# A change to a kernel

A Trainium2 kernel in raw Bass. Each change is traced through the code before it is run; then its result is given, and at the end why.

## The inputs

From the reference program:

~~~python
D_MODEL = 1024
BATCH = 1
SEQ = 256
DEPTH = 2
MLA_HEADS = 8
MLA_Q_LORA = 512
MLA_KV_LORA = 256
MLA_NOPE = 128
MLA_ROPE = 64
MLA_V = 128
ROPE_THETA = 10000.0
DIFF_HEADS = 8
DIFF_HEAD_DIM = 64
D_FF_DENSE = 2816
N_EXPERTS = 8
TOP_K = 2
D_FF_EXPERT = 3584
Q_BLOCK = 128
EPS = 1e-6
N_DENSE = (DEPTH + 1) // 2
N_MOE = DEPTH // 2
W_CQ = MLA_Q_LORA
W_CKV = MLA_KV_LORA
W_KR = MLA_ROPE
W_DQ = DIFF_HEADS * 2 * DIFF_HEAD_DIM
W_DK = DIFF_HEADS * 2 * DIFF_HEAD_DIM
W_DV = DIFF_HEADS * 2 * DIFF_HEAD_DIM
D_IN = W_CQ + W_CKV + W_KR + W_DQ + W_DK + W_DV
MLA_OUT = MLA_HEADS * MLA_V
DIFF_OUT = DIFF_HEADS * 2 * DIFF_HEAD_DIM
kernel_name = "hybrid_mla_diffattn_gated_moe_encoder"
~~~

The reference program's inputs, by name, type and shape:

~~~text
x: float32 [1, 256, 1024]
positions: int32 [1, 256]
attn_norm_g: float32 [2, 1024]
w_in: float32 [2, 1024, 3904]
w_gate: float32 [2, 1024, 2048]
mla_q_norm_g: float32 [2, 512]
mla_kv_norm_g: float32 [2, 256]
mla_w_uq: float32 [2, 512, 1536]
mla_w_ukv: float32 [2, 256, 2048]
mla_qn_nope_g: float32 [2, 128]
mla_qn_rope_g: float32 [2, 64]
mla_kn_nope_g: float32 [2, 128]
mla_kn_rope_g: float32 [2, 64]
diff_qn_g: float32 [2, 64]
diff_kn_g: float32 [2, 64]
diff_lam_q1: float32 [2, 64]
diff_lam_k1: float32 [2, 64]
diff_lam_q2: float32 [2, 64]
diff_lam_k2: float32 [2, 64]
diff_subln_g: float32 [2, 128]
w_branch_a: float32 [2, 1024, 1024]
w_branch_b: float32 [2, 1024, 1024]
w_out: float32 [2, 1024, 1024]
ffn_norm_g: float32 [2, 1024]
dense_w_gate: float32 [1, 1024, 2816]
dense_w_up: float32 [1, 1024, 2816]
dense_w_down: float32 [1, 2816, 1024]
moe_w_router: float32 [1, 1024, 8]
moe_w_gate: float32 [1, 8, 1024, 3584]
moe_w_up: float32 [1, 8, 1024, 3584]
moe_w_down: float32 [1, 8, 3584, 1024]
~~~

## The kernel

This version passes the check below. Parts that the changes do not touch are left out, as marked.

~~~python
from contextlib import ExitStack
import numpy as np
import concourse.bass as bass
from concourse import mybir
F32 = mybir.dt.float32
F32R = mybir.dt.float32r
BF16 = mybir.dt.bfloat16
U32 = mybir.dt.uint32
I32 = mybir.dt.int32
ALU = mybir.AluOpType
ACT = mybir.ActivationFunctionType
AX = mybir.AxisListType
P = 128
T = 256
TT = T // P
D = 1024
DB = D // P
DEPTH = 2
HEADS = 8
QLB, KLB = 4, 2
ROPE = 64
HALF = ROPE // 2
# ... lines 23 to 25 left out
EXPERTS = 8
EXP_CHUNKS = 3584 // 512
CAP = P
MAX_ROUNDS = -(-T // CAP)
TWO_PI_HI, TWO_PI_MID = 6.28125, 0.0019350051879882812
TWO_PI_LO = float(2 * np.pi - 6.28125 - 0.0019350051879882812)
PI_IN = 3.1415925
ROUND = 12582912.0
LAMBDA_INIT = [0.8 - 0.6 * float(np.exp(-0.3 * l)) for l in range(DEPTH)]
def columns(*parts):
    at, n = {}, 0
    for name, width in parts:
# ... lines 38 to 47 stand in the diff
PIECES = dict(cq=(0, 3), kv=(1, 2), dq0=(4, 5), dk0=(6, 7), qr=(8,), v=(9,), qn0=(10,), kn=(11,),
              dv0=(12, 13), qn1=(14,), dq1=(15, 16), dv1=(17, 18), dk1=(19, 20), g0=(21, 22), g1=(23, 24), g2=(25, 26),
              g3=(27, 28), a0=(29, 30), a1=(31, 32), b0=(33, 34), b1=(35, 36), o=(37, 38, 39, 40))
# ... lines 51 to 58 left out
PRE = 2 * ATT_PIECES + len(DENSE)
PIECE = 2048
# ... lines 61 to 70 left out
CHUNKS = ("kv", "cq", "dq0", "dk0", "qr", "qn0", "kn0", "kn1", "qn1", "dq1", "dk1")
# ... lines 72 to 77 left out
BANKS = ("proj0", "proj1", "proj2", "score0", "score1", "trans0", "trans1", "ctx")
def bank_table():
    jobs, used = {}, {b: 0 for b in BANKS}
    def put(l, bank, *names):
        for name in names:
            jobs[l, name] = (bank, used[bank])
            used[bank] += 1
    def turns(l, which):
        put(l, "trans0", which + "0")
        put(l, "score0", which + "1")
        put(l, "trans0", which + "2")
        put(l, "score1", which + "3")
    for l in range(DEPTH):
# ... lines 91 to 96 stand in the diff
        put(l, "score1", "dq0.1", "v0.1", "v1.1", "kn0.1")
        for h in range(HEADS):
            put(l, f"score{h % 2}", f"S{h}")
        for d in range(HEADS):
            put(l, "score0", f"E{d}.0")
            put(l, "score1", f"E{d}.1")
# ... lines 103 to 140 left out
JOBS, MOE_START = bank_table()
# ... lines 142 to 146 left out
def along(k, rnd, per_rnd, e=0, per_e=0):
    v = k
    for reg, per in ((rnd, per_rnd), (e, per_e)):
        v = v + reg * per if isinstance(reg, int) else reg * per + v
    return v
def first_round(rnd):
    return isinstance(rnd, int) and rnd == 0
def gran(k, rnd, e=0):
    return along(k, rnd, GRANS, e, PER_EXPERT)
def step_no(c, rnd, e=0):
    return along(c, rnd, EXPERTS * EXP_CHUNKS, e, EXP_CHUNKS)
def step_use(name, s, rnd, e=0):
# ... lines 159 to 172 stand in the diff
        def place(name, shape, at, dt=F32):
            return nc.alloc_sbuf_tensor_at(name, [P] + shape, dt, offset=at)
        top = [SBUF_AT]
        def keep(name, shape, dt=F32):
            t = place(name, shape, top[0], dt)
            n = 4
            for s in shape:
                n *= s
# ... lines 181 to 187 stand in the diff
        eps = keep("eps", [1])
        mx, nmx, sums, rcp = (keep(n, [12]) for n in ("mx", "nmx", "sums", "rcp"))
        ss, ms, ry, rq = (keep(n, [STAT_COLS]) for n in ("ss", "ms", "ry", "rq"))
        ssx, msx, epsx, rsx, rqx = (keep(n, [2 * DEPTH, TT]) for n in ("ssx", "msx", "epsx", "rsx", "rqx"))
        rt = keep("rt", [6, TT, EXPERTS])
        sc1 = keep("sc1", [8, TT])
        back = keep("back", [5, 2, TT])
        back_at = keep("back_at", [2, TT], U32)
# ... lines 196 to 201 left out
        w_next, w_now = keep("w_next", [1]), keep("w_now", [1])
        idx = keep("idx", [1], U32)
        selb = keep("selb", [TT * EXPERTS], BF16)
        x_tok = keep("x_tok", [TT, D])
# ... lines 206 to 209 left out
        base = top[0]
        K = 1024
# ... lines 212 to 223 left out
        gates = place("gates", [TT, 2 * D], base + 44 * K)
        qrT = place("qrT", [HEADS // 2, T], base + 60 * K)
        v_mla = place("v_mla", [TT, D], base + 64 * K)
        ob = place("ob", [TT, D], base + 64 * K)
        hT_hi, hT_lo = (place(n, [DB, T], base + at * K, F32R) for n, at in (("hT_hi", 72), ("hT_lo", 80)))
        obT_hi, obT_lo = (place(n, [DB, T], base + at * K, F32R) for n, at in (("obT_hi", 72), ("obT_lo", 80)))
        oaT_hi, oaT_lo = (place(n, [DB, T], base + at * K, F32R) for n, at in (("oaT_hi", 88), ("oaT_lo", 96)))
# ... lines 231 to 236 stand in the diff
        rspare = place("rspare", [512], base + 109 * K + 512)
        junk = place("junk", [D], base + 109 * K + 512, BF16)
        lamv = place("lamv", [DEPTH, 4, 64], base + 44 * K)
# ... lines 240 to 243 left out
        ang, revs = (place(n, [TT, HALF], base + at * K) for n, at in (("ang", 52), ("revs", 53)))
# ... lines 245 to 253 left out
        grow = place("grow", [D], base + 32 * K)
        y_sent = place("y_sent", [D], base + 32 * K)
        y_hi = place("y_hi", [D], base + 32 * K, F32R)
        he_hi, he_lo = (place(n, [DB, CAP], base + at * K, F32R) for n, at in (("he_hi", 84), ("he_lo", 88)))
        hidT_hi, hidT_lo = (place(n, [4, CAP], base + at * K, F32R) for n, at in (("hidT_hi", 92), ("hidT_lo", 94)))
        hidT_end = [place(n, [4, CAP], base + at * K, F32R) for n, at in (("hidT_end_hi", 84), ("hidT_end_lo", 86))]
# ... lines 260 to 265 stand in the diff
        y_lo = place("y_lo", [D], base + 108 * K, F32R)
        zeros = place("zeros", [D], base + 108 * K)
        junk_r = place("junk_r", [D], base + 84 * K, BF16)
        ps = {b: ctx.enter_context(nc.psum_tensor(f"ps_{b}", [P, 2 * T], F32)) for b in BANKS}
        full = {b: sem(f"{b}_full") for b in BANKS}
        free = {b: sem(f"{b}_free") for b in BANKS}
# ... lines 272 to 276 left out
        piece_lo = sem("piece_lo")
        hi_used = sem("hi_used")
        piece_used = sem("piece_used")
# ... lines 280 to 286 stand in the diff
        angle_ready = sem("angle_ready")
        sin_ready = sem("sin_ready")
        lam_dot = sem("lam_dot")
# ... lines 290 to 342 left out
        y_hi_ready = sem("y_hi_ready")
# ... lines 344 to 353 left out
        gran_done = sem("gran_done")
# ... lines 355 to 359 left out
        y_ready = sem("y_ready")
# ... lines 361 to 374 left out
        def zbuf_before(l, name):
# ... lines 376 to 378 left out
            before = CHUNKS[i % len(CHUNKS)]
            return JOBS[i // len(CHUNKS), "KR" if before == "kv" else before + "b"]
        def table(which, k, t, n, half=slice(0, ROPE)):
            ap = tabs[:, which, k, t, half]
            return ap.unsqueeze(1).broadcast_to((P, n, ap.shape[-1]))
# ... lines 384 to 387 left out
        def x_count(l, which):
            return {(0, 0): 0, (0, 1): 4, (1, 0): 8, (1, 1): 12}[l, which]
# ... lines 390 to 398 stand in the diff
                if g >= RAW:
# ... lines 400 to 407 stand in the diff
            for dst, src in ((lamv[:], lam_vecs), (posr[:], pos_row), (posc[:], pos_col)):
                sp.dma_start(dst, src).then_inc(pos_in, 16)
# ... lines 410 to 412 left out
            sp.wait_ge(piece_used, at + 32)
            sp.dma_start(grow[:], ffn_row).then_inc(row_in, 16)
            sp.dma_start(wr[:], w_router).then_inc(row_in, 16)
            def fill(n, src):
                sp.dma_start(w_raw[n], src).then_inc(gran_full[n], 16)
            freed = [at + 32] * 4 + [at + 36, at + 37, at + 38] + [at + 40] * 4 + [at + 39, at + 40, at + 41]
            for n in range(WS):
                sp.wait_ge(piece_used, freed[n])
                fill(n, w_exp[n])
            sp.wait_ge(htok_ready, TT)
            sp.dma_start(h_rows.rearrange("(t p) d -> p t d", p=P), htok[:]).then_inc(rows_stored, 16)
            def one(arr, i):
                return arr[bass.ds(i, 1)].rearrange("a p n -> p (a n)")
            def refill(i, rnd):
                for n in range(WS):
                    sp.wait_ge(gran_done, along(n + 1 - WS, rnd, GRANS, i, WS))
# ... lines 429 to 431 left out
            sp.wait_ge(rounds_ready, 1)
            n = sp.value_load(nrnd[0:1, 0:1], min_val=1, max_val=MAX_ROUNDS)
            with sp.If(n > 1):
# ... lines 435 to 437 left out
                for half in range(2):
                    for t in range(TT):
                        sp.wait_ge(rows_out[t][half], MAX_ROUNDS)
            for half in range(2):
                for t in range(TT):
                    cols = slice(half * 512, (half + 1) * 512)
                    sp.wait_ge(rows_out[t][half], 1)
                    sp.dma_start(out[t * P:(t + 1) * P, cols], x_tok[:, t, cols]).then_inc(out_sent, 16)
            sp.wait_ge(out_sent, TT * 2 * 16)
        @block.tensor
        def _(pe):
            owed = []
            def release(sem_):
                owed.append(sem_)
# ... lines 452 to 457 left out
            def take(bank, n):
                pe.wait_ge(free[bank], n + 1)
                return ps[bank]
            def open_(l, name):
                return take(*JOBS[l, name])
            def mm(o, lhsT, rhs, k, n):
                m = nc.tensor.matmul(o, lhsT, rhs, start=(k == 0), stop=(k == n - 1))
                if k < n - 1:
                    pay(m)
                return m
            def three(o, x_h, x_l, w_h, w_l, first, last):
                m = nc.tensor.matmul(o, x_h, w_h, start=first, stop=False)
                pay(m)
                m2 = nc.tensor.matmul(o, x_l, w_h, start=False, stop=False)
                return m2, nc.tensor.matmul(o, x_h, w_l, start=False, stop=last)
            def product(l, job, g, t, x, k0, nk, w, c0=0, pitch=None, first=False, last=False, ends=False):
                bank, n = JOBS[l, job]
                o = take(bank, n) if first else ps[bank]
                x_h, x_l = x
# ... lines 477 to 483 left out
                if last:
                    m.then_inc(full[bank], 1)
# ... lines 486 to 491 left out
            def turn(l, job, srcs):
# ... lines 493 to 495 left out
                    m = nc.tensor.transpose(o[:, b * P:(b + 1) * P], src, c_("ident"))
                    if b < len(srcs) - 1:
                        pay(m)
                m.then_inc(full[bank], 1)
            def warm(l, job, n):
                bank, k = JOBS[l, job]
                o = take(bank, k)
                for i in range(n):
                    m = nc.tensor.transpose(o[:, 0:P], c_("ident"), c_("ident"))
# ... lines 505 to 510 stand in the diff
                if l == 0 and name == "x":
                    pe.wait_ge(x_in[min(j, 2)], 16)
# ... lines 513 to 516 left out
                turn(l, f"{name}{j}", blocks_of(x_tok, (2 * j, 2 * j + 1)))
# ... lines 518 to 527 left out
            def attention(l):
# ... lines 529 to 535 left out
                def first_piece():
                    for part, ready in enumerate((first_lo, piece_lo)):
                        pe.wait_ge(ready, 1)
                        pe.wait_ge(h_ready, 2 * part + 2)
                        for t in range(TT):
                            product(l, f"cq.{t}", at, t, h, 2 * part, 2, 512, 2 * part * 512, first=part == 0,
                                    ends=part == 1 and t == TT - 1)
# ... lines 543 to 559 left out
                def pair_scores(u):
# ... lines 561 to 567 left out
                    for q in range(TT):
                        for v, o, r in pair:
                            m = mm(o[:, q * T:(q + 1) * T], qrT[r, v // 2, q * P:(q + 1) * P], krT[r, :], TT + q, 4)
                            if q == TT - 1:
                                m.then_inc(full[JOBS[l, f"S{v}"][0]], 1)
                def scores(u):
                    d = u - HEADS
                    pe.wait_ge(operand, nth(OPERANDS, l, f"dk{d // 4}b"))
                    for c in range(2):
                        bank, _ = JOBS[l, f"E{d}.{c}"]
# ... lines 578 to 581 left out
                        m.then_inc(full[bank], 1)
# ... lines 583 to 590 left out
                def weigh(u):
                    pe.wait_ge(probT_ready, l * 2 * HEADS + u + 1)
                    o = open_(l, f"C{u}")
                    if u < HEADS:
                        pe.wait_ge(value, nth(VALUES, l, f"v{u // 4}.1"))
                        for k in range(TT):
                            m = mm(o[:, 0:T], blk(v_mla[:, k], u), probT[:, u % 2, k], k, TT)
                    else:
                        d = u - HEADS
                        pe.wait_ge(value, nth(VALUES, l, f"dv{d // 4}.1"))
                        for q in range(TT):
                            for k in range(TT):
                                m = mm(o[:, q * P:(q + 1) * P], probT[:, u % 2, k, q * P:(q + 1) * P],
                                       blk(v_diff[:, k], d), k, TT)
# ... lines 605 to 611 stand in the diff
                    proj("cq", 0, 0)
                    turn_x(l, "x", 2)
                    turn_x(l, "x", 3)
# ... lines 615 to 708 left out
                def out_(part, c, t):
# ... lines 710 to 712 left out
                    product(l, f"o{c}.{t}", g, t, mgT, 4 * part, 4, 512, first=part == 0, last=part == 1,
                            ends=t == TT - 1)
# ... lines 715 to 729 left out
            def dense(l):
                def in_(m, c, part, t):
# ... lines 732 to 734 left out
                    if c < FF_CHUNKS - 1:
                        product(l, f"ff{m}{c}.{t}", g, t, h, 4 * part, 4, 512, first=part == 0, last=part == 1,
                                ends=t == TT - 1)
# ... lines 738 to 787 left out
            def route(l):
# ... lines 789 to 801 left out
                m.then_inc(full["trans1"], 1)
# ... lines 803 to 806 left out
                E = EXPERTS
# ... lines 808 to 810 left out
                mm(o[:, 2 * E:4 * E], ranks[:, 1], selb[:, 0:2 * E], 0, 1).then_inc(full["proj2"], 1)
            def gather(bank_value):
                pe.wait_ge(rows_gained, 1)
                pe.wait_ge(gather_ready, 1)
                for half, bank in enumerate(("ctx", "trans1")):
# ... lines 816 to 820 left out
                    m.then_inc(full[bank], 1)
            def turn_rows(number, bank_value):
                pe.wait_ge(herow_in, number)
                for half, bank in enumerate(("ctx", "trans1")):
# ... lines 825 to 827 left out
                        m = nc.tensor.transpose(o[:, b * CAP:(b + 1) * CAP], herow[:, c:c + P], c_("ident"))
                    m.then_inc(full[bank], 1)
            def slot_columns(ready, value):
                pe.wait_ge(weights_ready, ready)
                o = take("proj2", value)
                for t in range(TT):
                    m = mm(o[:, 0:2], G[:, t], pair[:, t], t, TT)
                m.then_inc(full["proj2"], 1)
            def scatter_matrix(value):
                o = take("proj2", value)
                for t in range(TT):
                    m = nc.tensor.transpose(o[:, t * P:(t + 1) * P], G[:, t], c_("ident"))
# ... lines 840 to 847 stand in the diff
                    m = nc.tensor.matmul(o, a_hi, w_h, start=first, stop=False)
                    if owed:
                        m.then_inc(owed.pop(0), 1)
                    nc.tensor.matmul(o, a_lo, w_h, start=False, stop=False)
                    return nc.tensor.matmul(o, a_hi, w_l, start=False, stop=last)
                def granule(k, e):
                    pe.wait_ge(gran_lo, gran(k + 1, rnd, e))
                    return w_hi[k % HS][:], w_low[k % WS]
                def project(m_, s, e):
                    o = take(f"proj{m_}", step_use(f"proj{m_}", s, rnd, e))
                    for half in range(2):
                        if m_ == 0 and s % EXP_CHUNKS == 0:
                            pe.wait_ge(he_ready, along(2 * (s // EXP_CHUNKS) + half + 1, rnd, 2 * EXPERTS, e, 2))
                        h, lo_ = granule(first_gran(s) + 2 * m_ + half, e)
# ... lines 862 to 865 left out
                        if half == 0:
                            m.then_inc(gran_done, 1)
                    m.then_inc(full[f"proj{m_}"], 1)
# ... lines 869 to 871 left out
                def turn(s, e):
                    pe.wait_ge(hid_ready, step_use("hid", s + 1, rnd, e))
                    o = take("trans0", step_use("trans0", s, rnd, e))
                    for f in range(4):
                        m = nc.tensor.transpose(o[:, f * CAP:(f + 1) * CAP], hid_e[:, f * P:(f + 1) * P], c_("ident"))
                        if owed and f < 3:
                            m.then_inc(owed.pop(0), 1)
                    m.then_inc(full["trans0"], 1)
                def down(s, k0, e):
                    c = s % EXP_CHUNKS
                    if c == 0:
                        for b in range(2):
# ... lines 884 to 889 stand in the diff
                            turn(s + 1, e)
                        order = [(k, b) for k in range(2) for b in range(2)]
                        if half and c == EXP_CHUNKS - 1:
                            order = [(k, b) for b in range(2) for k in range(2)]
                        for k, b in order:
                            f = half * 2 + k
                            at_ = slice(k * D + b * 512, k * D + (b + 1) * 512)
                            m = three(ps[f"score{b}"][:], x_h[:, f], x_l[:, f], h[:, at_], lo_[:, at_],
                                      c == 0 and f == 0, c == EXP_CHUNKS - 1 and f == 3)
                            if c == EXP_CHUNKS - 1 and f == 3:
                                m.then_inc(full[f"score{b}"], 1)
                        if half == 0 or c < EXP_CHUNKS - 1:
                            m.then_inc(gran_done, 1)
# ... lines 903 to 930 left out
                for s in range(2, EXP_CHUNKS):
                    step(s, last)
                    if s == 3:
                        scatter_matrix(bank_use("proj2", EXPERTS, rnd))
                down(EXP_CHUNKS - 1, first_gran(EXP_CHUNKS), last)
# ... lines 936 to 944 stand in the diff
                if l % 2 == 0:
                    dense(l)
# ... lines 947 to 956 left out
        def _(act):
            def fresh(bank, n):
                act.wait_ge(full[bank], n + 1)
                return ps[bank]
            def of(l, name):
                return fresh(*JOBS[l, name])
            def gave(l, name):
                act.drain().then_inc(free[JOBS[l, name][0]], 1)
# ... lines 965 to 990 left out
            def row_squares(l, which):
                if (l, which) == (0, 0):
                    for part in range(3):
                        act.wait_ge(x_in[part], 16)
# ... lines 995 to 1002 left out
                roots(rsx[:, n], [(ssx[:, n], rsx[:, n], D, eps[:, 0:1])]).then_inc(xs_ready, 1)
            def sums_of(l, *names):
                parts = []
# ... lines 1006 to 1019 left out
                roots(ry[:, STAT[names[0]][0]:STAT[names[-1]][1]], parts).then_inc(squared, 1)
# ... lines 1021 to 1027 left out
            def roots_of(l, name):
# ... lines 1029 to 1032 left out
                parts = []
# ... lines 1034 to 1037 left out
                roots(ry[:, a:b], parts).then_inc(squared, 1)
# ... lines 1039 to 1313 left out
            def scatter_matrix(value):
                o = fresh("proj2", value)
                A(S[:], o[:, 0:T], ACT.Copy).then_inc(scatter_ready, 1)
                act.drain().then_inc(free["proj2"], 1)
            def experts(rnd):
                def high(k, e):
                    n = k % WS
                    act.wait_ge(gran_full[n], along((k // WS + 1) * 16, rnd, GRANS // WS * 16, e, PER_EXPERT // WS * 16))
                    if k >= HS or not first_round(rnd):
                        act.wait_ge(gran_done, gran(k + 1 - HS, rnd, e))
                    A(w_hi[k % HS][:], w_raw[n], ACT.Copy).then_inc(gran_hi, 1)
                def silu_of_gate(s, e):
                    o = fresh("proj0", step_use("proj0", s, rnd, e))
                    act.wait_ge(hid_ready, step_use("hid", s, rnd, e))
                    A(silu_e[:], o[:], ACT.Silu).then_inc(silu_ready, 1)
                    act.drain().then_inc(free["proj0"], 1)
                def turned(s, e):
                    o = fresh("trans0", step_use("trans0", s, rnd, e))
                    x_h = hidT_end[0] if isinstance(e, int) and e and s == EXP_CHUNKS - 1 else hidT_hi
# ... lines 1333 to 1343 stand in the diff
                    if s:
                        high(down0, e)
                    if s == EXP_CHUNKS + 1:
# ... lines 1347 to 1368 left out
                if first_round(rnd):
                    act.wait_ge(rsx_ready, 2 * DEPTH)
# ... lines 1371 to 1379 left out
                for s in range(2, EXP_CHUNKS):
                    step(s, last, s < EXP_CHUNKS - 1)
                    if s == 3:
                        scatter_matrix(bank_use("proj2", EXPERTS, rnd))
                turned(EXP_CHUNKS - 1, last)
# ... lines 1385 to 1394 stand in the diff
                    dense(l)
                else:
                    act.preload_act_table_set(exp_ln)
                    route(l)
            act.preload_act_table(ACT.Silu)
            act.wait_ge(full["trans1"], MOE_START["trans1"])
            act.wait_ge(full["proj2"], MOE_START["proj2"])
# ... lines 1402 to 1408 left out
        def _(dve):
            V = nc.vector
            def fresh(bank, n):
                dve.wait_ge(full[bank], n + 1)
                return ps[bank]
            def of(l, name):
                return fresh(*JOBS[l, name])
            def gave(l, name):
                dve.drain().then_inc(free[JOBS[l, name][0]], 1)
# ... lines 1418 to 1421 left out
            def lo(g):
# ... lines 1423 to 1426 left out
                V.tensor_tensor(low[g % RAW][:, 0:w], raw[g % RAW][:, 0:w], high[g % HIGH][:, 0:w].bitcast(F32),
                                ALU.subtract).then_inc(piece_lo, 1)
# ... lines 1429 to 1432 left out
            def turned_x(l, name, j):
# ... lines 1434 to 1436 left out
                for b in range(2):
                    k = 2 * j + b
                    V.scalar_tensor_tensor(hT_lo[:, k], o[:, b * T:(b + 1) * T],
                                           g_(l, "ffn" if which else "attn", k), hT_hi[:, k].bitcast(F32),
                                           ALU.mult, ALU.subtract).then_inc(h_ready, 1)
# ... lines 1442 to 1513 left out
            def turned_lat(l, job, at, n):
                o = of(l, job)
                dve.wait_ge(lat_hi_ready, l * (KLB + QLB) + at + n)
                for b in range(n):
                    i = at + b
                    gain = g_(l, "kv_lat", i) if i < KLB else g_(l, "q_lat", i - KLB)
                    V.scalar_tensor_tensor(lat_lo[:, i], o[:, b * T:(b + 1) * T], gain, lat_hi[:, i].bitcast(F32),
                                           ALU.mult, ALU.subtract).then_inc(lat_ready, 1)
# ... lines 1522 to 1528 left out
                V.tensor_copy(pair[:, :, 1], c_("row_no"))
                for t in range(TT):
                    V.tensor_scalar(ang[:, t], c_("inv_freq"), poscf[:, t:t + 1], None, ALU.mult)
# ... lines 1532 to 1566 left out
            def attention(l):
                at = ATT_AT[l]
                def top(u):
# ... lines 1570 to 1578 left out
                    slope = c_("slope")[:, d:d + 1]
                    for c in range(2):
                        o = of(l, f"E{d}.{c}")
                        V.scalar_tensor_tensor(dprob[:, d % 2, c].rearrange("p a b -> p (a b)"),
                                               dist[:].rearrange("p a b -> p (a b)"), slope, o[:], ALU.mult, ALU.add)\
                            .then_inc(free[f"score{c}"], 1)
# ... lines 1585 to 1707 left out
                def low_ob(j):
                    o = of(l, f"ob{j}")
                    dve.wait_ge(ob_hi_ready, l * DB + 2 * j + 2)
                    for b in range(2):
                        k = 2 * j + b
                        V.scalar_tensor_tensor(obT_lo[:, k], o[:, b * T:(b + 1) * T], g_(l, "sub"),
                                               obT_hi[:, k].bitcast(F32), ALU.mult, ALU.subtract).then_inc(ob_ready, 1)
# ... lines 1715 to 1769 left out
            def first_low(k):
                dve.wait_ge(gran_hi, k + 1)
                V.tensor_tensor(w_low[k], w_raw[k], w_hi[k][:].bitcast(F32), ALU.subtract).then_inc(gran_lo, 1)
# ... lines 1773 to 1829 left out
            def route(l):
# ... lines 1831 to 1834 left out
                E = EXPERTS
# ... lines 1836 to 1863 left out
                        V.scalar_tensor_tensor(sc[:, t], src[:, t], sc1[:, m_, t:t + 1], c_("first_wins"),
                                               ALU.is_equal, ALU.mult)
# ... lines 1866 to 1869 left out
                        V.tensor_scalar(onehot[:, t], c_("first_wins"), sc1[:, f_, t:t + 1], None, ALU.is_equal)
# ... lines 1871 to 1873 left out
                dve.drain().then_inc(free["trans1"], 1)
# ... lines 1875 to 1897 left out
            def count_rounds(l):
                E = EXPERTS
# ... lines 1900 to 1913 left out
                    m = V.tensor_scalar(G[:, t], c_("slot_no"), slots_of[:, t, bass.ds(e, 1)], None, ALU.is_equal)
# ... lines 1915 to 1922 left out
                    m = V.tensor_scalar(G[:, t], c_("slot_no"), slots_of[:, t, 0:1], rsx[:, n, t:t + 1], ALU.is_equal,
                                        ALU.mult)
# ... lines 1925 to 1932 left out
            def slot_columns(value):
                o = fresh("proj2", value)
                V.tensor_copy(idx[:], o[:, 1:2]).then_inc(idx_ready, 1)
                V.tensor_copy(w_next[:], o[:, 0:1])
                dve.drain().then_inc(free["proj2"], 1)
            def weights_on():
# ... lines 1939 to 1951 stand in the diff
                    h = he_hi[:, half * 4:half * 4 + 4].rearrange("p a b -> p (a b)")
                    m = V.tensor_tensor(he_lo[:, half * 4:half * 4 + 4].rearrange("p a b -> p (a b)"),
                                        ps[bank][:], h.bitcast(F32), ALU.subtract)
                    m.then_inc(he_ready, 1)
                    dve.drain().then_inc(free[bank], 1)
# ... lines 1957 to 1962 left out
                        V.tensor_tensor(rt[:, 5, t], onehot[:, t], c_("first_wins"), ALU.mult)
# ... lines 1964 to 1983 left out
            def add_back(n, number):
                dve.wait_ge(back_in, number(16 * (n + 1)))
                t = n // 2
                V.tensor_tensor(x_tok[:, t], x_tok[:, t], herow[:], ALU.add).then_inc(back_added, 1)
                dve.drain()
            def experts(rnd):
# ... lines 1990 to 1993 left out
                def turned(s, e):
                    dve.wait_ge(hidT_hi_ready, step_no(s + 1, rnd, e))
                    x_h, x_l = hidT_end if isinstance(e, int) and e and s == EXP_CHUNKS - 1 else (hidT_hi, hidT_lo)
# ... lines 1997 to 1999 left out
                    dve.drain().then_inc(free["trans0"], 1)
                def hidden(s, e):
# ... lines 2002 to 2004 left out
                    dve.drain().then_inc(free["proj1"], 1)
                def step(s, e, more_steps=True):
# ... lines 2007 to 2009 left out
                    if s == EXP_CHUNKS + 1:
                        dve.wait_ge(y_hi_ready, along(2, rnd, 2 * EXPERTS, e, 2))
# ... lines 2012 to 2064 left out
                for s in range(2, EXP_CHUNKS):
                    step(s, last, s < EXP_CHUNKS - 1)
                    if s > 2:
                        add_back(s - 3, lambda n: along(n, rnd, 2 * TT * 16))
# ... lines 2069 to 2076 stand in the diff
                place8 = slots_of[:, :, 0:EXPERTS]
# ... lines 2078 to 2087 stand in the diff
                    dense(l)
                else:
                    route(l)
# ... lines 2091 to 2096 left out
        def _(pool):
            G_ = nc.gpsimd
            def tables(l):
                a, _ = CONST["rope_g"]
# ... lines 2101 to 2126 left out
            for l in range(DEPTH):
# ... lines 2128 to 2134 left out
                pool.wait_ge(full[bank], n + 1)
# ... lines 2136 to 2160 left out
            def gather_rows(rnd, e):
                pool.wait_ge(idx_ready, along(1, rnd, EXPERTS, e, 1))
                pool.wait_ge(he_ready, along(0, rnd, 2 * EXPERTS, e, 2))
                G_.indirect_dma_start(herow[:], None, h_rows, bass.IndirectOffsetOnAxis(ap=idx[:, 0:1], axis=0))\
                    .then_inc(herow_in, 16)
            def store_rows(rnd, e):
                pool.wait_ge(y_hi_ready, along(2 * e + 2, rnd, 2 * EXPERTS))
                pool.dma_start(y_rows[e * CAP:(e + 1) * CAP, :], y_sent[:]).then_inc(y_stored, 16)
            def fetch_back(rnd):
                pool.wait_ge(back_ready, along(1, rnd, 1))
                pool.wait_ge(he_ready, along(2 * EXPERTS, rnd, 2 * EXPERTS))
                pool.wait_ge(y_stored, along(16 + 16 * STORED, rnd, 16 * STORED))
                for n in range(2 * TT):
                    t, k = n // 2, n % 2
                    if n:
                        pool.wait_ge(back_added, along(n, rnd, 2 * TT))
# ... lines 2177 to 2180 left out
            for e in range(1, EXPERTS):
                gather_rows(0, e)
                if e == 1:
                    G_.memset(zeros[0:1, :], 0.0).then_inc(zeros_set, 1)
                    pool.wait_ge(zeros_set, 1)
                    pool.dma_start(y_rows[ZERO_ROW:ZERO_ROW + 1, :], zeros[0:1, :]).then_inc(y_stored, 16)
# ... lines 2187 to 2190 left out
            with pool.If(n > 1):
                with pool.Fori(1, n) as rnd:
                    pool.wait_ge(back_added, along(0, rnd, 2 * TT))
                    for e in range(EXPERTS):
                        gather_rows(rnd, e)
# ... lines 2196 to 2207 stand in the diff
    put("row_no", p[:, None] + P * np.arange(TT))
    put("first_wins", np.arange(EXPERTS, 0, -1)[None])
    freq = np.float32(10000.0) ** (-np.arange(HALF, dtype=np.float32) / np.float32(HALF))
    put("inv_freq", freq[None])
    put("slope", -(2.0 ** -(np.arange(1, HEADS + 1))) * (1 / DIFF_SCALE))
    put("rope_g", np.stack([f["mla_qn_rope_g"], f["mla_kn_rope_g"]], axis=1).reshape(1, -1))
    return c
def layout(a):
    f = {k: np.asarray(v) for k, v in a.items()}
    L = DEPTH
# ... lines 2218 to 2222 left out
        return cols(np.concatenate([v, v], axis=1))
    gains = np.concatenate([cols(f["attn_norm_g"]), cols(f["ffn_norm_g"]), cols(f["mla_q_norm_g"]),
                            cols(f["mla_kv_norm_g"]), cols(f["mla_qn_nope_g"]), cols(f["mla_kn_nope_g"]),
                            twice(f["diff_qn_g"]), twice(f["diff_kn_g"]), cols(f["diff_subln_g"])], axis=2)
    lam = np.stack([f["diff_lam_q1"], f["diff_lam_k1"], f["diff_lam_q2"], f["diff_lam_k2"]], axis=1)
    w_pre = np.zeros((PRE, P, PIECE), np.float32)
    def put(g, w):
        w = w.reshape(P, -1)
        w_pre[g, :, 0:w.shape[1]] = w
# ... lines 2232 to 2260 left out
    w_router = kp(f["moe_w_router"][0]).reshape(P, -1)
    E, C = EXPERTS, EXP_CHUNKS
    g, u = (np.moveaxis(kp(f[n][0]).reshape(E, P, 2, 4, C, 512), (4, 2), (1, 2)).reshape(E * C, 2, P, GRAN)
            for n in ("moe_w_gate", "moe_w_up"))
    d = f["moe_w_down"][0].reshape(E * C, 2, 2, P, D).transpose(0, 1, 3, 2, 4).reshape(E * C, 2, P, GRAN)
    stream = [g[0], u[0]]
    for n in range(1, E * C):
        stream += [g[n], u[n], d[n - 1]]
# ... lines 2269 to 2276 stand in the diff
    from concourse.bass_utils import run_bass_kernel_spmd
    nc = bacc.Bacc("TRN2", target_bir_lowering=False, num_devices=1)
    arrays = {f"in_{k}": np.ascontiguousarray(v) for k, v in layout(inputs).items()}
    args = [nc.dram_tensor(k, v.shape, mybir.dt.from_np(v.dtype), kind="ExternalInput").ap() for k, v in arrays.items()]
    out = nc.dram_tensor("out_rows", (T, D), F32, kind="ExternalOutput").ap()
    h_rows = nc.dram_tensor("h_rows", (T, D), F32).ap()
    y_rows = nc.dram_tensor("y_rows", (ZERO_ROW + 1, D), F32).ap()
# ... lines 2284 to 2286 left out
~~~

## The check

Each version is built for the chip and then run in the instruction-level simulator with its race detector on. The run must end, and the outputs must be finite and agree with the reference within bounds. A version can fail by a data race, a semaphore race, a deadlock, NaN or inf, wrong values, a read of memory that it has not written, or a refusal by the build. The simulator fills memory that was never written with NaN and refuses most reads of bytes that still belong to an earlier tile.

## Change 1, to the kernel above

~~~diff
--- before.py
+++ after.py
@@ -38,10 +38,10 @@
         at[name] = (n, n + width)
         n += width
     return at, n
-CONST, CONST_COLS = columns(("ident", P), ("slope", HEADS), ("inv_freq", HALF), ("rope_g", DEPTH * 2 * ROPE),
-                            ("before", P), ("ones", P), ("slot_no", CAP), ("first_wins", EXPERTS), ("row_no", TT))
 GAIN, GAIN_COLS = columns(("attn", DB), ("ffn", DB), ("q_lat", QLB), ("kv_lat", KLB), ("qn", 1), ("kn", 1),
                           ("dq", 1), ("dk", 1), ("sub", 1))
+CONST, CONST_COLS = columns(("ident", P), ("gains", DEPTH * GAIN_COLS), ("slope", HEADS), ("inv_freq", HALF), ("rope_g", DEPTH * 2 * ROPE),
+                            ("before", P), ("ones", P), ("slot_no", CAP), ("first_wins", EXPERTS), ("row_no", TT))
 STAT, STAT_COLS = columns(("kv", TT), ("kr", TT), ("cq", TT), ("dq0", 16), ("dk0", 16), ("qr", 16), ("qn0", 8),
                           ("kn0", 8), ("kn1", 8), ("qn1", 8), ("dq1", 16), ("dk1", 16), ("ob", 16))
 GROUP = dict(kv=256, kr=64, cq=512, dq0=64, dk0=64, qr=64, qn0=128, kn0=128, kn1=128, qn1=128, dq1=64, dk1=64, ob=128)
@@ -91,6 +91,8 @@
         turns(l, "x")
         put(l, "proj0", "cq.0", "qr.0", "kn1.0")
         put(l, "proj1", "cq.1", "qr.1", "kn1.1")
+        if l == 0:
+            put(l, "proj2", "blank")
         put(l, "proj2", "kv.0", "dk0.0", "qn0.0", "dv0.0")
         put(l, "ctx", "kv.1", "dk0.1", "qn0.1", "dv0.1", *(f"C{u}" for u in range(2 * HEADS)), "b0.1", "o1.0")
         put(l, "score0", "dq0.0", "v0.0", "v1.0", "kn0.0")
@@ -159,14 +161,15 @@
     return step_no(MOE_START.get(name, 0) + s, rnd, e)
 def first_gran(s):
     return 6 * s - 2 if s else 0
-MOE_USES = dict(ctx=(10, 1), trans1=(10, 1), proj2=(9, 1), score0=(8, 1), score1=(8, 1))
+MOE_USES = dict(ctx=(9, 1), trans1=(9, 1), proj2=(10, 1), score0=(9, 1), score1=(8, 1))
+COMBINED = ((("ctx", EXPERTS), ("trans1", EXPERTS)), (("score0", EXPERTS), ("proj2", EXPERTS + 1)))
 STORED = EXPERTS - 1
 ZERO_ROW = STORED * CAP
 def bank_use(bank, k, rnd, e=0):
     per_rnd, per_e = MOE_USES[bank]
     return along(MOE_START[bank] + k, rnd, per_rnd, e, per_e)
 SBUF_AT = 16512
-def build(nc, x_rows, pos_row, pos_col, const, gains, lam_vecs, w_pre, ffn_row, w_router, w_exp, out, h_rows, y_rows):
+def build(nc, x_rows, pos_row, pos_col, const, lam_vecs, w_pre, ffn_row, w_router, w_exp, out, h_rows, y_rows):
     with ExitStack() as ctx:
         def sem(name):
             return ctx.enter_context(nc.semaphore(name))
@@ -181,7 +184,7 @@
             top[0] += -(-n // 32) * 32
             return t
         cst = keep("cst", [CONST_COLS])
-        gn = keep("gn", [DEPTH, GAIN_COLS])
+        gn = place("gn", [DEPTH, GAIN_COLS], SBUF_AT + 4 * CONST["gains"][0])
         lams = keep("lams", [DEPTH, 8])
         poscf = keep("poscf", [TT])
         marks = keep("marks", [8])
@@ -231,6 +234,7 @@
         mgT_hi, mgT_lo = (place(n, [DB, T], base + at * K, F32R) for n, at in (("mgT_hi", 88), ("mgT_lo", 96)))
         lat_hi, lat_lo = (place(n, [KLB + QLB, T], base + at * K, F32R) for n, at in (("lat_hi", 88), ("lat_lo", 96)))
         krT = place("krT", [T], base + 104 * K)
+        blank = place("blank", [P], base + 104 * K)
         dist = place("dist", [TT, T], base + 105 * K)
         tabs = place("tabs", [2, 2, TT, ROPE], base + 107 * K)
         cs = place("cs", [2, TT, HALF], base + 109 * K)
@@ -260,6 +264,7 @@
         silu_e, hid_e = place("silu_e", [4 * P], base + 96 * K), place("hid_e", [4 * P], base + 98 * K)
         G = place("G", [TT, CAP], base + 100 * K)
         S = place("S", [T], base + 102 * K, F32R)
+        S32 = place("S32", [T], base + 102 * K)
         htok = place("htok", [TT, D], base + 104 * K)
         ranks = place("ranks", [2, P], base + 76 * K, BF16)
         herow = place("herow", [D], base + 104 * K)
@@ -280,7 +285,7 @@
         ident_in = sem("ident_in")
         x_in = [sem(f"x_in{n}") for n in range(3)]
         const_in = sem("const_in")
-        gains_in = sem("gains_in")
+        blank_set = sem("blank_set")
         pos_in = sem("pos_in")
         row_in = sem("row_in")
         eps_set = sem("eps_set")
@@ -390,9 +395,10 @@
         block = ctx.enter_context(nc.Block())
         @block.sync
         def _(sp):
-            a, b = CONST["ident"]
+            a, b = CONST["ident"][0], CONST["gains"][1]
             sp.dma_start(cst[:, a:b], const[:, a:b]).then_inc(ident_in, 16)
             rows = x_rows.rearrange("(t p) d -> p t d", p=P)
+            sp.dma_start(x_tok[:, :, 256:512], rows[:, :, 256:512]).then_inc(x_in[1], 16)
             sp.dma_start(raw[0][:, 0:PIECE // 2], w_pre[0, :, 0:PIECE // 2]).then_inc(first_full, 16)
             sp.dma_start(raw[0][:, PIECE // 2:], w_pre[0, :, PIECE // 2:]).then_inc(piece_full[0], 16)
             def load(g):
@@ -400,8 +406,8 @@
                     sp.wait_ge(piece_used, g - RAW + 1)
                 w = width(g)
                 sp.dma_start(raw[g % RAW][:, 0:w], w_pre[g, :, 0:w]).then_inc(piece_full[g % RAW], 16)
+            sp.dma_start(x_tok[:, :, 512:], rows[:, :, 512:]).then_inc(x_in[2], 16)
             load(1)
-            sp.dma_start(x_tok[:, :, 512:], rows[:, :, 512:]).then_inc(x_in[2], 16)
             load(2)
             load(3)
             sp.dma_start(cst[:, b:], const[:, b:]).then_inc(const_in, 16)
@@ -505,6 +511,14 @@
                     if i == n - 2:
                         m.then_inc(full[bank], 1)
                 m.then_inc(free[bank], 1)
+            def turn_blank(n, ends=False):
+                bank, _ = JOBS[0, "blank"]
+                for i in range(n):
+                    m = nc.tensor.transpose(ps[bank][:, 0:P], blank[:], blank[:])
+                    if ends and i == n - 2:
+                        m.then_inc(full[bank], 1)
+                if ends:
+                    m.then_inc(free[bank], 1)
             def blocks_of(rows, blocks):
                 return [rows[:, t, k * P:(k + 1) * P] for k in blocks for t in range(TT)]
             def turn_x(l, name, j):
@@ -605,7 +619,9 @@
                     m.then_inc(full["ctx"], 1)
                 if l == 0:
                     turn_x(l, "x", 0)
+                    turn_blank(4)
                     turn_x(l, "x", 1)
+                    turn_blank(16, True)
                     first_piece()
                 else:
                     pe.wait_ge(h_ready, h_count(l, 0, 4))
@@ -840,8 +856,12 @@
                 m.then_inc(full["proj2"], 1)
             def combine(t, half, bank, value):
                 o = take(bank, value)
-                for n, y in enumerate((y_hi, y_lo)):
-                    m = mm(o[:], S[:, t * P:(t + 1) * P], y[:, half * 512:(half + 1) * 512], n, 2)
+                c = slice(half * 512, (half + 1) * 512)
+                if half == 0:
+                    for n, y in enumerate((y_hi, y_lo)):
+                        m = mm(o[:], S[:, t * P:(t + 1) * P], y[:, c], n, 2)
+                else:
+                    m = mm(o[:], S32[:, t * P:(t + 1) * P], y_sent[:, c], 0, 1)
                 m.then_inc(full[bank], 1)
             def experts(rnd):
                 def three(o, a_hi, a_lo, w_h, w_l, first, last):
@@ -884,6 +904,19 @@
                             take(f"score{b}", bank_use(f"score{b}", s // EXP_CHUNKS, rnd, e))
                     pe.wait_ge(hid_turned, step_no(s + 1, rnd, e))
                     x_h, x_l = hid_parts(s, e)
+                    if isinstance(e, int) and e and c == EXP_CHUNKS - 1:
+                        parts = [granule(k0 + half, e) for half in range(2)]
+                        for b in range(2):
+                            for f in range(4):
+                                h, lo_ = parts[f // 2]
+                                at_ = slice(f % 2 * D + b * 512, f % 2 * D + (b + 1) * 512)
+                                m = three(ps[f"score{b}"][:], x_h[:, f], x_l[:, f], h[:, at_], lo_[:, at_],
+                                          False, f == 3)
+                                if b and f == 1:
+                                    m.then_inc(gran_done, 1)
+                            m.then_inc(full[f"score{b}"], 1)
+                        release(gran_done)
+                        return
                     for half in range(2):
                         h, lo_ = granule(k0 + half, e)
                         if half and isinstance(e, int) and e and s == EXP_CHUNKS - 2:
@@ -936,9 +969,15 @@
                 settle()
                 pe.wait_ge(scatter_ready, along(1, rnd, 1))
                 for half in range(2):
-                    pe.wait_ge(y_ready, along(1 + half, rnd, 2))
-                    for t, bank in enumerate(("ctx", "trans1")):
-                        combine(t, half, bank, bank_use(bank, EXPERTS + half, rnd))
+                    if half == 0:
+                        pe.wait_ge(y_ready, along(1, rnd, 1))
+                    else:
+                        pe.wait_ge(y_hi_ready, along(2 * EXPERTS, rnd, 2 * EXPERTS))
+                    for t, (bank, k) in enumerate(COMBINED[half]):
+                        combine(t, half, bank, bank_use(bank, k, rnd))
+            pe.wait_ge(blank_set, 1)
+            open_(0, "blank")
+            turn_blank(12)
             pe.wait_ge(ident_in, 16)
             for l in range(DEPTH):
                 attention(l)
@@ -1333,11 +1372,11 @@
                     A(x_h[:].rearrange("p a b -> p (a b)"), o[:], ACT.Copy).then_inc(hidT_hi_ready, 1)
                 def outputs(e):
                     act.wait_ge(y_stored, along(16, rnd, 16 * STORED, e, 16))
-                    y = y_hi if isinstance(e, int) else y_sent
                     for b in range(2):
+                        y = y_hi if isinstance(e, int) and b == 0 else y_sent
                         o = fresh(f"score{b}", bank_use(f"score{b}", 0, rnd, e))
                         A(y[:, b * 512:(b + 1) * 512], o[:], ACT.Identity, scale=w_now[:, 0:1]).then_inc(y_hi_ready, 1)
-                        if not isinstance(e, int):
+                        if not isinstance(e, int) or b:
                             act.drain().then_inc(free[f"score{b}"], 1)
                 def step(s, e, more_steps=True):
                     down0, next0 = first_gran(s) + 4, first_gran(s + 1)
@@ -1385,10 +1424,8 @@
                 outputs(last)
             rows = x_rows.rearrange("(t p) d -> p t d", p=P)
             nc.scalar.dma_start(x_tok[:, :, 0:256], rows[:, :, 0:256]).then_inc(x_in[0], 16)
-            nc.scalar.dma_start(gn[:], gains).then_inc(gains_in, 16)
-            nc.scalar.dma_start(x_tok[:, :, 256:512], rows[:, :, 256:512]).then_inc(x_in[1], 16)
             act.preload_act_table_set(exp_ln)
-            act.wait_ge(gains_in, 16)
+            act.wait_ge(ident_in, 16)
             for l in range(DEPTH):
                 attention(l)
                 if l % 2 == 0:
@@ -1939,13 +1976,11 @@
                 V.tensor_copy(w_now[:], w_next[:])
                 dve.drain()
             def low_outputs(number):
-                for b in range(2):
-                    dve.wait_ge(y_hi_ready, number(b + 1))
-                    half = slice(b * 512, (b + 1) * 512)
-                    m = V.scalar_tensor_tensor(y_lo[:, half], ps[f"score{b}"][:], w_now[:, 0:1],
-                                               y_hi[:, half].bitcast(F32), ALU.mult, ALU.subtract)
-                    m.then_inc(y_ready, 1)
-                    dve.drain().then_inc(free[f"score{b}"], 1)
+                dve.wait_ge(y_hi_ready, number(1))
+                half = slice(0, 512)
+                V.scalar_tensor_tensor(y_lo[:, half], ps["score0"][:], w_now[:, 0:1], y_hi[:, half].bitcast(F32),
+                                       ALU.mult, ALU.subtract).then_inc(y_ready, 1)
+                dve.drain().then_inc(free["score0"], 1)
             def gathered(value, halves=(0, 1)):
                 for half, bank in zip(halves, (("ctx", "trans1")[h] for h in halves)):
                     dve.wait_ge(he_hi_ready, value(half + 1))
@@ -2069,8 +2104,8 @@
                 turned(EXP_CHUNKS - 1, last)
                 low_outputs(lambda n: along(n, rnd, 2 * EXPERTS, last, 2))
                 for half in range(2):
-                    for t, bank in enumerate(("ctx", "trans1")):
-                        o = fresh(bank, bank_use(bank, EXPERTS + half, rnd))
+                    for t, (bank, k) in enumerate(COMBINED[half]):
+                        o = fresh(bank, bank_use(bank, k, rnd))
                         a = x_tok[:, t, half * 512:(half + 1) * 512]
                         V.tensor_tensor(a, a, o[:], ALU.add).then_inc(rows_out[t][half], 1)
                         dve.drain().then_inc(free[bank], 1)
@@ -2078,10 +2113,11 @@
                 dve.drain()
                 V.tensor_scalar(place8, place8, float(-CAP), None, ALU.add)
                 dve.drain()
+            V.memset(blank[:], 0.0).then_inc(blank_set, 1)
             V.memset(eps[:], EPS).then_inc(eps_set, 1)
             for n, s in enumerate(free.values()):
                 V.memset(marks[:, n:n + 1], 0.0).then_inc(s, 1)
-            dve.wait_ge(gains_in, 16)
+            dve.wait_ge(ident_in, 16)
             for l in range(DEPTH):
                 attention(l)
                 if l % 2 == 0:
@@ -2196,12 +2232,13 @@
                         if e:
                             store_rows(rnd, e - 1)
                     fetch_back(rnd)
-def constants(f):
+def constants(f, gains):
     c = np.zeros((P, CONST_COLS), np.float32)
     def put(name, a):
         c[:, CONST[name][0]:CONST[name][1]] = a
     p = np.arange(P)
     put("ident", np.eye(P))
+    put("gains", gains.reshape(P, -1))
     put("ones", 1.0)
     put("before", p[:, None] < p[None, :])
     put("slot_no", np.arange(CAP)[None])
@@ -2269,8 +2306,8 @@
     w_exp = np.concatenate(stream + [d[E * C - 1]], axis=0)
     pos = f["positions"]
     return dict(
-        x_rows=f["x"][0], pos_row=np.repeat(pos, P, axis=0), pos_col=pos.reshape(TT, P).T, const=constants(f),
-        gains=gains, lam_vecs=np.broadcast_to(lam[None], (P, L, 4, 64)), w_pre=w_pre,
+        x_rows=f["x"][0], pos_row=np.repeat(pos, P, axis=0), pos_col=pos.reshape(TT, P).T, const=constants(f, gains),
+        lam_vecs=np.broadcast_to(lam[None], (P, L, 4, 64)), w_pre=w_pre,
         ffn_row=np.broadcast_to(f["ffn_norm_g"][1][None], (P, D)), w_router=w_router, w_exp=w_exp)
 def kernel(**inputs):
     import concourse.bacc as bacc
~~~

### Trace

1. The hunks, in order.
   - GAIN moves above CONST, and CONST gains a 54-column "gains" entry after "ident".
   - Job "blank" is added on bank proj2, layer 0.
   - MOE_USES changes for ctx, trans1, proj2 and score0; COMBINED is added; the `gains` argument goes.
   - `gn` becomes an alias inside `cst`. New names are `blank` (base+104K) and `S32` (base+102K). Semaphore gains_in is replaced by blank_set.
   - SP: the identity DMA covers the gains, x columns 256:512 move to this queue, and the x 512: load goes ahead of load(1).
   - PE: turn_blank, its calls, `combine`, a new branch in `down`, and new combine waits.
   - ACT: outputs, DMA starts, ident_in wait. DVE: low_outputs, combine adds, blank memset, ident_in wait.
   - Host: gains packed into const.

2. Is `gn` at the right bytes? GAIN_COLS = 8+8+4+2+1+1+1+1+1 = 27, so the gains take 54 columns, 128 to 182. `cst` is the first `keep`, at SBUF_AT, and `gn` is at SBUF_AT + 512. `gains.reshape(P, -1)` has 54 columns in [DEPTH, GAIN_COLS] order. The DMA `cst[:, a:b]` runs from 0 to 182 and `const[:, b:]` covers the rest, so every column is written once. ACT and DVE replace `gains_in, 16` with `ident_in, 16`, and one DMA increments ident_in. The alias is covered.

3. Space: old cst has 818 columns, 3272 bytes, padded to 3296, plus gn 216 padded to 224, total 3520. The new cst has 872 columns, 3488 bytes, exactly 109·32. `base` falls by 32 bytes and stays 32-aligned. Nothing grows.

4. Blank job on proj2. It is use 0, so kv.0 becomes use 1. `open_(0, "blank")` waits free[proj2] >= 1, which the DVE marks memset supplies. turn_blank(12) and turn_blank(4) increment nothing. turn_blank(16, True) puts full +1 on i = 14 and free +1 on i = 15. Then full = 1 and free = 2. kv.0 takes with free >= 2 and its consumer waits full >= 2, which only kv.0's own increment can give. The later numbers come from JOBS and MOE_START, so they shift together. Could a turn between the blanks touch proj2? x0 uses trans0, x1 uses score0, and first_piece uses the cq banks proj0 and proj1. No conflict.

5. Who writes `blank` before it is read? `V.memset(blank[:], 0.0).then_inc(blank_set, 1)`, and PE does `pe.wait_ge(blank_set, 1)` before the first transpose. Both transpose operands are fp32 SBUF and the output is fp32 PSUM, 128 columns. The overlapping `krT` at base+104K is filled from a kr transpose on PE. That PE work follows all blank transposes in program order, and the Trainium skill's TensorE page states that MATMULs start and complete in program order; a writer waiting on that transpose's full therefore comes after the blank reads. `dist` starts at 105K and blank ends at 104.5K. Some placements are left out, so an early user of 104K cannot be excluded from the print.

6. x loads: x_in[1] still receives a single 16 and now comes from SP. Readers use the same per-part waits. The queue change therefore alters no count. SP's early loads do not depend on ACT, so the new position does not block.

7. MoE bank counts. Per round ctx is used by eight experts and one combine: 9. trans1 likewise. proj2 has eight slot_columns, scatter at index 8, combine at index 9: 10. score0 has eight experts and one combine at index 8: 9. score1 has 8. These match MOE_USES. In round 0, take("score0", M+8) waits free >= M+9: one initial, M earlier, eight experts, the last given by DVE in low_outputs. take("proj2", M+9) waits M+10, the last given by ACT after scatter. DVE then frees each after its add. In round 1 expert 0 takes score0 at M+9, needing M+10, which the combine's free supplies. Balanced.

8. Is score1 freed exactly once for the last expert? ACT's `if not isinstance(e, int) or b` drains and frees for b = 1; DVE no longer frees it. For b = 0 ACT does not free and DVE does, after its subtract. One release each.

9. combine waits. y_ready now rises once per round, matched by along(1, rnd, 1). Half 1 waits y_hi_ready 16 + 16·rnd, the count after the last expert's second half; only ACT increments it, 2 per expert. Half 0 goes through DVE, which waited along(1, rnd, 16, 7, 2) = 15 in round 0. While PE reads y_hi columns 0:512, ACT may write y_sent 512:1024: disjoint bytes of the 32K buffer.

10. Are the half-1 operands legal and written? y_sent 512: is written by ACT in fp32 under that name. S32 is the bytes of S, written by ACT as F32R; it holds a 0/1 selection, so reading it as fp32 gives the same values. PE has waited scatter_ready. Both operands are fp32, output 512 fp32, one bank, start and stop both set by `mm(..., 0, 1)`. The y_lo second half is no longer written, and half 1 no longer reads it. Overwriting y_sent next round needs a new score full, which PE issues after these combines.

11. New branch in `down` for the last chunk, s = 6, k0 = first_gran(7) = 40. Both granules are awaited first. Could that deadlock? ACT's high(41) waits gran_done 42−HS. Granules 38 and 39, from down(5), increment directly because c = 5 < 6; the projection's owed increment is paid in the following `three` or turn. So 40 are done before the wait on 41. With 40 done, high(41)'s wait for 42−HS is met by any HS of at least 2; HS is left out. WS is 14 by the `freed` list.

12. Ordering inside the branch: b = 0 runs f 0..3, then full[score0]; b = 1 runs f 0..3. Granule 40 is last read at b = 1, f = 1, exactly where gran_done is incremented. Granule 41 is last read at f = 3, and its increment is owed and paid by the later `settle()`. start is False because chunk 0 opened the group; stop at f == 3. ACT may read score0 while PE writes score1: different banks. The tail of old `down` is partly left out, but its printed exclusion, half 1 of the last chunk, corresponds to this `release`.

13. Weighing: no printed count disagrees. The riskiest new access is PE's half-1 read of `y_sent` with S32, closed by `pe.wait_ge(y_hi_ready, along(2 * EXPERTS, rnd, 2 * EXPERTS))` and the scatter_ready wait. Residual doubt lies in left-out placements near 104K and in the unseen HS. The forecast is that the version passes.

Verdict before the run: it passes the check (chance of passing: 80 in 100).

### Result

The version read memory that it had not written, or went out of bounds.

~~~text
RuntimeError: Attempt to read data for sbuf tensor gn_50 (id: 7) accessed memory that's potentially conflicting with
  - cst_49 (line 177, 
~~~

## Trying a fix

The message, cut after "line 177,", refuses a read of gn_50 because its bytes conflict with cst_49. The change places `gn` as its own tensor at SBUF_AT + 4·128 = SBUF_AT + 512, inside `cst`, whose columns 128 to 182 hold the gains. Its former DMA into `gn[:]` is gone; `cst[:, a:b]` now writes those bytes, so they belong to `cst`. The `ident_in` wait orders the read but does not change the owner. The `gn = place(...)` line sets the fault off. A repair must read the gains through `cst`; a view keeps the single DMA and the packing. `S32` is the same slip: ACT writes those bytes as `S`, and PE reads them as `S32`. A bitcast of `S` mends it. `y_sent` columns 512: are written under that name.

~~~diff
--- before.py
+++ after.py
@@ -185,5 +185,5 @@
             return t
         cst = keep("cst", [CONST_COLS])
-        gn = place("gn", [DEPTH, GAIN_COLS], SBUF_AT + 4 * CONST["gains"][0])
+        gn = cst[:, CONST["gains"][0]:CONST["gains"][1]].rearrange("p (l g) -> p l g", l=DEPTH)
         lams = keep("lams", [DEPTH, 8])
         poscf = keep("poscf", [TT])
@@ -265,5 +265,4 @@
         G = place("G", [TT, CAP], base + 100 * K)
         S = place("S", [T], base + 102 * K, F32R)
-        S32 = place("S32", [T], base + 102 * K)
         htok = place("htok", [TT, D], base + 104 * K)
         ranks = place("ranks", [2, P], base + 76 * K, BF16)
@@ -862,5 +861,5 @@
                         m = mm(o[:], S[:, t * P:(t + 1) * P], y[:, c], n, 2)
                 else:
-                    m = mm(o[:], S32[:, t * P:(t + 1) * P], y_sent[:, c], 0, 1)
+                    m = mm(o[:], S[:, t * P:(t + 1) * P].bitcast(F32), y_sent[:, c], 0, 1)
                 m.then_inc(full[bank], 1)
             def experts(rnd):
~~~

Gains and selection matrix are now read through the tensors that wrote them, at the same addresses and with the same semaphores, so both ownership conflicts should close. No count or space total changes. The risk is that a left-out use of `gn` needs a tensor handle where it now gets a view, or that a later fault near 104K or in the last `down` was hidden. Ordinary slicing works on a view, so passing is likely. Chance of passing: 80 in 100.

The patched version passed the check.

The run confirms the patch for the check, not on a chip. Bytes and waits stay as before, so it only quiets the check and gives up nothing of the change. No run tested the `S32` hunk alone, so that conflict is unproven. "A repair must read the gains through `cst`" is too strong: the earlier `keep("gn", [DEPTH, GAIN_COLS])` with its own DMA passed. The forecast's remark on other uses of `gn` guessed at left-out lines.

## Why change 1 failed

The rule that decides the case is that the simulator refuses most reads through one tensor of bytes that another tensor holds; it comes from the message and the check's text. Before the change, `gn` had its own `keep` space and its own `dma_start(gn[:], gains)`, so the name that was read was the name that was written.

On a chip only bytes count: the DMA fills columns 0 to 182, and ACT and DVE do `wait_ge(ident_in, 16)`, the full DMA increment. The printed code shows no harm there. Not run on a chip.

The trace in hindsight. Step 2 went wrong. It checked offset, column range and wait, then ended "The alias is covered", assuming that a write through `cst` counts as a write of `gn`. The check's text warns of bytes that belong to an earlier tile, and the diff shows `place("gn", ...)` as a fresh allocation with its DMA into `gn[:]` removed. That was enough to see it.

Step 10 made the same slip with `S32`: "reading it as fp32 gives the same values" speaks of the chip, not of the checker's owner of the bytes. It is likely a second failure of the same kind, which no run showed because `gn` is met first; the patched version reads `S` through a bitcast. Step 10 did apply the name test to `y_sent`, rightly.

Step 13 ranked the read of `y_sent` with S32 as riskiest but called it closed by two semaphore waits; a wait orders the read and does not change which name wrote the bytes. It did not name `gn` at all, and its forecast of a pass was wrong. The bank and semaphore counts of steps 4, 7, 8 and 9 recount correctly.

To carry over. When a change places a new tensor name over bytes that another name's DMA or instruction fills, check that the last write to those bytes before each read under the new name was made under that name too. A slice, `rearrange` or `bitcast` of the written tensor keeps its owner; a second allocation at the same offset does not.
